# A change to a kernel

A Trainium2 kernel in Tile. Each change is traced through the code before it is run; then its result is given, and at the end why.

## The inputs

From the reference program:

~~~python
D_MODEL = 1024
BATCH = 1
SEQ = 1024
DEPTH = 2
CTX_LEN = 256
GRID_W = 64
MLA_HEADS = 4
QK_NOPE = 64
QK_ROPE = 32
V_DIM = 64
Q_LORA = 256
KV_LORA = 128
ATTN_W = MLA_HEADS * V_DIM
Q_BLOCK = 128
ROPE_BASE = 10000.0
AXIS_DIM = QK_ROPE // 2
AXIS_FREQS = AXIS_DIM // 2
CONV_W = 256
CONV_K = 31
FOURIER_W = 256
FOURIER_GROUPS = 4
FOURIER_GDIM = FOURIER_W // FOURIER_GROUPS
SGU_W = 256
SGU_GROUPS = 4
SGU_GDIM = SGU_W // SGU_GROUPS
CHUNK = 128
MIX_W = ATTN_W + CONV_W + FOURIER_W + SGU_W
Q_OFF = 0
KV_OFF = Q_OFF + Q_LORA
ROPE_OFF = KV_OFF + KV_LORA
CONV_OFF = ROPE_OFF + QK_ROPE
FOUR_OFF = CONV_OFF + 2 * CONV_W
SGU_OFF = FOUR_OFF + FOURIER_W
GATE_OFF = SGU_OFF + 2 * SGU_W
IN_DIM = GATE_OFF + MIX_W
RMS_EPS = 1e-6
LN_EPS = 1e-5
DEPTH_2 = 1
MEM_LEN = 256
A_HEADS = 4
A_QK_DIM = 64
A_V_DIM = 2 * A_QK_DIM
B_HEADS = 4
B_HEAD_DIM = 64
DILATED_PATTERNS = ((128, 1), (512, 4), (2048, 16))
DILATED_BLK = 128
C_HEADS = 4
C_HEAD_DIM = 64
IDX_HEADS = 8
IDX_DIM = 64
def setup_inputs(seed=0):
    out = dict(first_inputs(seed))
    for name, value in second_inputs(seed + 1).items():
        if name != "x":
            out[name + "_2"] = value
    return out
def setup_inputs(seed=0):
    import zlib
    import numpy as np
    out = dict(_drawn_inputs(seed))
    spreads = {}
    factors = {'ctx': 8.0,
     'c_ctx': 3.421,
     'b_ada': 4.029,
     'norm_g': 5.925,
     'q_norm_g': 8.0,
     'w_uq': 3.15,
     'kv_norm_g': 8.0,
     'conv_b': 8.0,
     'conv_ln_g': 8.0,
     'conv_ln_b': 8.0,
     'b_pw': 8.0,
     'b_fourier': 8.0,
     'sgu_ln_g': 8.0,
     'sgu_ln_b': 8.0,
     'b_s': 2.747,
     'lam_q1_2': 6.112,
     'lam_k1_2': 5.173,
     'norm_mem_2': 5.234,
     'norm_memkv_2': 3.687,
     'conv_b_2': 11.74,
     'lam_q2_2': 4.678,
     'lam_k2_2': 3.669}
    for name, (base, spread) in spreads.items():
        noise = np.random.default_rng([zlib.crc32(name.encode()), seed]).standard_normal(out[name].shape)
        drawn = base * np.exp(spread * noise) if base else spread * noise
        out[name] = __import__('jax').numpy.asarray(drawn.astype(out[name].dtype))
    for name, factor in factors.items():
        out[name] = (out[name] * factor).astype(out[name].dtype)
    return out
~~~

## The kernel

This version passes the check below. Parts that the changes do not touch are left out, as marked.

~~~python
import math
from contextlib import ExitStack
import numpy as np
import concourse.bass as bass
import concourse.tile as tile
from concourse import mybir
F32 = mybir.dt.float32
F32R = mybir.dt.float32r
I32 = mybir.dt.int32
BF16 = mybir.dt.bfloat16
AF = mybir.ActivationFunctionType
ALU = mybir.AluOpType
# ... lines 13 to 27 left out
class Body:
    def __init__(self, ctx, tc, I, out, dbg=None):
        self.tc, self.nc, self.I, self.out, self.dbg = tc, tc.nc, I, out, dbg
        e = ctx.enter_context
        self.const = e(tc.tile_pool(name="const", bufs=1))
        self.pg = e(tc.tile_pool(name="pg", bufs=NPAGES))
# ... lines 34 to 40 stand in the diff
    def mm(self, out, a, b, start=True, stop=True):
        self.log.append(self.nc.tensor.matmul(out, a, b, start=start, stop=stop).ins)
    def tr(self, out, src, ident=None):
        self.log.append(self.nc.tensor.transpose(out, src, self.ident if ident is None else ident).ins)
    def load(self, dst, src, ahead=120):
# ... lines 46 to 54 left out
    def page(self, name, dt=F32):
        return self.pg.tile([128, 2048 if dt == BF16 else 1024], dt, name=name, tag="pg")
    def ring(self, name, tag, dt=F32):
        return self.pg.tile([128, 1024], dt, name=name, tag=tag, bufs=RAW if tag == "wr" else PARTS)
    def half(self, name, dt=F32, tag="half", bufs=4, n=512):
        return self.sm.tile([128, n], dt, name=name, tag=tag, bufs=bufs)
    def small(self, name, n=8):
        return self.sm.tile([128, n], F32, name=name, tag=f"s{n}", bufs=3 if n > 32 else 8)
    def bank(self, name, tag="b"):
        return self.ps.tile([128, 512], F32, name=name, tag=tag, bufs=2 if tag == "b" else 1)
    def bank2(self, name):
        return self.ps.tile([128, 1024], F32, name=name, tag="b2", bufs=2)
# ... lines 67 to 73 left out
    def tick(self, n=1):
        for _ in range(n):
            for b in self.back:
                if b:
                    i = b.pop(0)()
                    if i is not None:
                        self.after(i, 1)
    def flush(self):
# ... lines 82 to 87 stand in the diff
        (eng or self.lo_engine()).tensor_tensor(lo, src, hi.bitcast(F32), op=ALU.subtract)
    def plan(self, srcs, parts=True):
        for s in srcs:
            self.queue.append([s, parts, None, None, None])
    def _load(self):
# ... lines 93 to 99 left out
    def _part(self):
# ... lines 101 to 108 left out
        self.split(q[2], q[3], q[4])
    def take(self):
        i = self.taken
        self.taken += 1
        n = len(self.queue)
        while self.parted <= min(i + PARTS - 1, n - 1):
            if self.loaded <= self.parted:
                self._load()
            self._part()
        while self.loaded < min(i + PARTS - 1 + RAW, n):
            self._load()
        q = self.queue[i]
        return (q[3], q[4]) if q[1] else q[2]
    def mm3(self, out, pairs, first=True, last=True):
        mm = self.mm
        n = len(pairs)
        for i, ((ah, al), (bh, bl)) in enumerate(pairs):
            mm(out, al, bh, start=(first and i == 0), stop=False)
            mm(out, ah, bl, start=False, stop=False)
            mm(out, ah, bh, start=False, stop=(last and i == n - 1))
    def rsqrt(self, v, n):
        V = self.nc.vector
        yi = self.sm.tile([128, 24], I32, name="yi", tag="yi", bufs=8)[:, :n]
        t = self.small("nt", 24)[:, :n]
        V.tensor_scalar(yi, v.bitcast(I32), 1, None, op0=ALU.logical_shift_right)
        V.tensor_scalar(yi, yi, -1.0, float(0x5F3759DF), op0=ALU.mult, op1=ALU.add)
        y = yi.bitcast(F32)
        for _ in range(3):
# ... lines 137 to 140 left out
    def ln_stats(self, views):
        V = self.nc.vector
        n = len(views)
        mv = self.small("mv", 8)
        for i, v in enumerate(views):
# ... lines 146 to 149 left out
        ve = self.small("ve")
        V.tensor_scalar(ve[:, :n], m2[:, :n, 1], LN_EPS, None, op0=ALU.add)
        return [mv[:, 2 * i:2 * i + 1] for i in range(n)], self.rsqrt(ve[:, :n], n)
    def setup(self):
        nc, I, c = self.nc, self.I, self.const
        self.ident = c.tile([128, 128], F32, name="ident")
        nc.sync.dma_start(self.ident, I["k_ident"])
        self.ones = c.tile([128, 1], F32, name="ones")
        nc.gpsimd.memset(self.ones, 1.0)
# ... lines 159 to 164 left out
        for i in range(NV // 128):
            r = self.small("vrow", 128)
# ... lines 167 to 169 left out
    def clear(self, x):
        self.nc.gpsimd.tensor_copy(x, self.zero[0:x.shape[0]].to_broadcast(list(x.shape)))
    def new_sum(self):
        return [None]
    def add_square(self, s, x, scale=1.0, eng=None):
        w = x.shape[1]
        sq = self.page("sq")[:, :w]
        self.nc.scalar.activation(sq, x, AF.Square, scale=scale)
        if s[0] is None:
            s[0] = sq
        else:
            (eng or self.nc.vector).tensor_tensor(s[0], s[0], sq, op=ALU.add)
    def add_square_halves(self, s, x, scale=1.0):
        if s[0] is None:
            s[0] = self.page("ssum")
            self.nc.scalar.activation(s[0], x, AF.Square, scale=scale)
            return
        for c in (slice(0, 512), slice(512, 1024)):
            sq = self.half("sqh")
            self.nc.scalar.activation(sq, x[:, c], AF.Square, scale=scale)
            self.nc.vector.tensor_tensor(s[0][:, c], s[0][:, c], sq, op=ALU.add)
# ... lines 191 to 196 left out
    def token_sums(self, s, p, c0):
        n = s.shape[1] // 128
        for i in range(n):
            self.mm(p[:, c0 + i:c0 + i + 1], s[:, i * 128:(i + 1) * 128], self.ones)
    def rstd(self, sums, dims, eps=RMS_EPS):
        p = self.bank("pss")
        v = self.small("ms", 24)
        c = 0
        for s, d in zip(sums, dims):
            n = s.shape[1] // 128
            self.token_sums(s, p, c)
# ... lines 208 to 211 left out
    def spread(self, r, b):
        for i in range(r.shape[1]):
            self.tr(b[:, i * 128:(i + 1) * 128], r[:, i:i + 1].to_broadcast([128, 128]))
        return b
    def rows(self, r, name):
        t = self.page(name)
        self.nc.scalar.copy(t, self.spread(r, self.bank2("pR")))
        return t
    def h_new(self, ctx=False):
        if not ctx:
            return [(self.page("hh", F32R), self.page("hl", F32R)) for _ in range(8)]
        p = [(self.page("hch", F32R), self.page("hcl", F32R)) for _ in range(2)]
        return [tuple(x[:, (k % 4) * 256:(k % 4) * 256 + 256] for x in p[k // 4]) for k in range(8)]
    def normed(self, x, R, dst, scale, shift=None, eng=None):
        V, S = self.nc.vector, self.nc.scalar
# ... lines 227 to 229 left out
        if shift is None:
            V.scalar_tensor_tensor(t, x, scale, R, op0=ALU.mult, op1=ALU.mult)
        else:
            V.tensor_tensor(t, x, R, op=ALU.mult)
            self.turn = not self.turn
            if self.turn:
# ... lines 236 to 238 left out
        self.split(t, *dst, eng)
    def gemm_cm(self, *args, **kw):
        for r in self.gemm_steps(*args, **kw):
            pass
        return r
    def gemm_steps(self, W, h, name, ctx=None, tick=1, order=None):
        m = W[0].shape[2]
        ks = list(order or range(W[0].shape[1]))
        x = c = None
        outs = []
        if h is not None:
            x = self.bank2(name)[:m]
            outs += [(x[:, s], lambda k, s=s: (h[k][0][:, s], h[k][1][:, s]))
                     for s in (slice(0, 512), slice(512, 1024))]
        if ctx is not None:
            c = self.bank(name + "c", "c")[:m, :256]
            outs.append((c, lambda k: ctx[k]))
        for k in ks:
            hi, lo = W[0][:, k, :], W[1][:, k, :]
            for o, v in outs:
                self.mm(o, lo, v(k)[0], start=(k == ks[0]), stop=False)
            for o, v in outs:
                self.mm(o, hi, v(k)[1], start=False, stop=False)
            for o, v in outs:
                self.mm(o, hi, v(k)[0], start=False, stop=(k == ks[-1]))
            if k == ks[-1]:
                self.tick(tick)
            yield x, c
    def gemm_tm(self, out, Ws, h, i, first=True, last=True):
        pairs = []
        for hi, lo in Ws:
            for kk in range(hi.shape[1]):
                a = tuple(v[:, i * 128:(i + 1) * 128] for v in h[len(pairs)])
                pairs.append((a, (hi[:, kk, :], lo[:, kk, :])))
        self.mm3(out, pairs, first, last)
    @staticmethod
    def chunks(w, cols=None):
        v = w.rearrange("(k p) c -> p k c", p=128)
        cols = range(0, w.shape[1], 128) if cols is None else cols
        return [v[:, :, c:c + 128] for c in cols]
    def ada_setup(self):
        nc = self.nc
        r = self.small("crow", 128)[:16]
        nc.sync.dma_start(r, self.I["cc"])
        s = self.small("csil", 128)[:16]
# ... lines 284 to 286 left out
        t = self.small("cst", 16)
# ... lines 288 to 292 left out
        self.split(c, self.cst[:, :, 0:2], self.cst[:, :, 2:4], nc.vector)
# ... lines 294 to 298 left out
    def ada_half(self, l, g, d):
        nc = self.nc
        V = nc.vector
        acc = self.bank("padr")[:4]
        n = 0
        for j in range(4):
            for x in self.take():
                for k in range(2):
                    self.mm(acc, self.cst[:, 2 * j + k, :], x[:, k, :], start=(n == 0), stop=(n == 15))
                    n += 1
        rows = self.half("adarow")[:4]
        nc.scalar.copy(rows, acc)
# ... lines 311 to 314 left out
    def ada_columns(self, l, g, b, j, n):
        V = self.nc.vector
        o = self.ada[l][:, g, :, j:j + n]
        bias = self.col(l * 128 + V_ADA + g * 8 + j, n)[:, None, :].to_broadcast([128, 2, n])
        for r in range(b.shape[1]):
            V.tensor_tensor(o, b[:, r], o if r else bias, op=ALU.add)
        if g == 1:
            V.scalar_tensor_tensor(
                o, o, 1.0, self.col(l * 128 + V_NORM + j, n)[:, None, :].to_broadcast([128, 2, n]),
                op0=ALU.add, op1=ALU.mult)
    def ada_loads(self, g):
        w = self.I["w_ada"][0].rearrange("(k p) c -> p k c", p=128)
        tiles = []
        for k in range(8):
            t = self.page("wada")
            self.load(t, w[:, k, g * 1024:(g + 1) * 1024], 1)
            tiles.append(t)
        return tiles
    def ada_first(self, g, tiles, parts):
        n = 4 if parts else 2
        acc = [self.bank("padf", t)[:n] for t in "cd"]
        for k, t in enumerate(tiles):
            a, W = self.cst32[:, k, :], [t]
            if parts:
                a, W = self.cst[:, k, :], [self.ring("wah", "wh", F32R), self.ring("wal", "wl", F32R)]
                self.split(t, *W, self.nc.vector)
            for i, w in enumerate(W):
                for d in range(2):
                    self.mm(acc[d], a, w[:, d * 512:(d + 1) * 512], start=(k == 0 and i == 0),
                            stop=(k == 7 and i == len(W) - 1))
        rows = self.page("adarow")[:n]
        for d in range(2):
            self.nc.scalar.copy(rows[:, d * 512:(d + 1) * 512], acc[d])
# ... lines 348 to 357 left out
        I = self.I
# ... lines 359 to 383 left out
    def finish(self, i, y, yc):
        hi, lo = self.page("fyh", F32R), self.page("fyl", F32R)
        self.split(y, hi, lo)
# ... lines 387 to 404 left out
        nc, I = self.nc, self.I
# ... lines 406 to 411 left out
    def channel_transform(self, dch, wf):
# ... lines 413 to 415 left out
        A = []
# ... lines 417 to 425 left out
    def layer1(self, l, h, hc, ctx_out, A):
        nc, I = self.nc, self.I
        V, S, G = nc.vector, nc.scalar, nc.gpsimd
# ... lines 429 to 713 left out
    def mla_start(self, l, h, hc, ctx_out):
        I = self.I
        V, S, G = self.nc.vector, self.nc.scalar, self.nc.gpsimd
# ... lines 717 to 766 left out
    def mla(self, l, st, yg, ctx_out):
        nc, I = self.nc, self.I
        V, S, G = nc.vector, nc.scalar, nc.gpsimd
# ... lines 770 to 842 left out
        V.tensor_tensor(rc, pr, rc, op=ALU.mult)
        pw = qproj(3)
        V.tensor_tensor(rsn, pw, rsn, op=ALU.mult)
        G.tensor_tensor(rc, rc, rsn, op=ALU.add)
# ... lines 847 to 851 left out
        for hd in range(4):
# ... lines 853 to 863 left out
        def unit(hd, qv, both, yd):
# ... lines 865 to 874 left out
            for i in range(2):
                if both:
# ... lines 877 to 884 left out
                    S.activation(x, p, AF.Exp, scale=scale, bias=st[:, 4 + i:5 + i],
                                 accum_out=st[:, 6 + i:7 + i])
# ... lines 887 to 890 left out
                S.activation(c, c, AF.Exp, scale=scale, bias=st[:, 4 + i:5 + i],
                             accum_out=st[:, 8 + i:9 + i])
# ... lines 893 to 933 left out
        for hd in range(4):
# ... lines 935 to 945 left out
    def residual(self, y, yc, xsrc, gate, sums, each, order=range(8)):
        V = self.nc.vector
        xs = []
        for m in range(8):
            W = self.take()
# ... lines 951 to 971 left out
    def residual_parts(self, y, xsrc, gate, prior, each, scale, order=range(8)):
        V = self.nc.vector
        h = []
        for m in range(8):
            W = self.take()
# ... lines 977 to 979 left out
            p, _ = self.gemm_cm(W, y, "pres", order=order)
            if gate is None:
# ... lines 982 to 984 left out
            h.append(self.scaled(x, scale(m)))
            each(m, x)
        return h
    def norm_h(self, xs, r, scale, shift=None, between=lambda: None):
        R = self.rows(r[:, :8], "R")
        ctx = r.shape[1] > 8
        S = self.nc.scalar
        h, hc = self.h_new(), None
        if ctx:
            Rc = self.sm.tile([128, 256], F32, name="Rc", tag="avt", bufs=4)
            S.copy(Rc, self.spread(r[:, 8:10], self.bank("pRc", "c"))[:, :256])
# ... lines 996 to 1002 left out
    def to_cm(self, tiles, each):
        w = len(tiles) * 128
        for k in range(8):
            b = (self.bank2 if w > 512 else self.bank)("ptr")[:, :w]
            for i, x in enumerate(tiles):
                self.tr(b[:, i * 128:(i + 1) * 128], x[:, k * 128:(k + 1) * 128])
            each(k, b)
    def tile_sums(self, tiles, ss, j):
        for i, x in enumerate(tiles):
            self.nc.vector.tensor_tensor_reduce(j, x, x, scale=1.0, scalar=0.0, op0=ALU.mult,
                                                op1=ALU.add, accum_out=ss[:, i:i + 1])
    def first(self):
        nc, I = self.nc, self.I
        V, S = nc.vector, nc.scalar
# ... lines 1017 to 1024 left out
        A = self.channel_load(0)
        x0 = [self.dr.tile([1024, 1024], F32, name="x0"), self.dr.tile([256, 1024], F32, name="xc0")]
        ss = self.small("ss", 16)
        tiles = []
        for i in range(10):
# ... lines 1030 to 1032 left out
            tiles.append(t)
        xT = [self.page("xT") for _ in range(8)]
        xcT = [self.page("xcT") for _ in range(2)]
        sq = self.page("sq")
        wa = [self.ada_loads(0)]
        self.tile_sums(tiles, ss, sq)
        V.tensor_scalar(ss[:, :10], ss[:, :10], 1.0 / D, RMS_EPS, op0=ALU.mult, op1=ALU.add)
        r = self.rsqrt(ss[:, :10], 10)
        def put(k, b):
            S.copy(xT[k], b)
        def putc(k, b):
            S.copy(xcT[k // 4][:, (k % 4) * 256:(k % 4) * 256 + 256], b)
        self.to_cm(tiles[:8], put)
        wa.append(self.ada_loads(1))
        self.to_cm(tiles[8:], putc)
# ... lines 1048 to 1056 left out
        A = self.channel_transform(*A)
        self.second_setup()
        y, yc = self.layer1(0, h, hc, True, A)
        A = self.channel_load(1)
# ... lines 1061 to 1080 left out
        A = self.channel_transform(*A)
        y, _ = self.layer1(1, h, hc, False, A)
# ... lines 1083 to 1089 left out
        V.tensor_tensor(gg, self.col(W_FG, 8), self.col(W_MIX, 8), op=ALU.mult)
# ... lines 1091 to 1093 left out
        r2 = self.small("r2", 16)
        for i in range(2):
            self.token_sums(s[i][0], p, 8 * i)
        V.tensor_scalar(r2[:, 0:8], p[:, 0:8], 1.0 / D, RMS_EPS, op0=ALU.mult, op1=ALU.add)
        r = self.rsqrt(r2[:, 0:8], 8)
        m2 = self.small("m2", 16)
# ... lines 1100 to 1106 left out
    def second_setup(self):
# ... lines 1108 to 1111 left out
        for i in range(3):
            w = 384
            oh = self.half("oh")[:32, :w]
            nc.scalar.dma_start(oh, self.I["k_oh"][:, i * w:(i + 1) * w])
            ad = self.half("ad")[:12, :w]
            nc.scalar.dma_start(ad, self.I["k_badd"][:, i * w:(i + 1) * w])
            p = self.bank("pgd")[:12, :w]
            self.mm(p, rb, oh)
# ... lines 1120 to 1130 left out
    def scores(self, qs, kk, L, name, mask=None):
        n, w = self.cut(L)
        p = self.bank2(name)
        for c in range(n):
            o = p[:, c * 512:c * 512 + w]
            self.mm(o, qs, kk[1][:, c * w:(c + 1) * w], start=True, stop=False)
            self.mm(o, qs, kk[0][:, c * w:(c + 1) * w], start=False, stop=mask is None)
            if mask is not None:
                self.mm(o, self.far, mask[:, c * w:(c + 1) * w], start=False, stop=True)
        return p.rearrange("p (c w) -> p c w", w=512)[:, :n, :w]
    def lam(self):
        nc = self.nc
        V, S = nc.vector, nc.scalar
        t = self.half("lam")
        nc.scalar.dma_start(t[:, :256], self.rows_bcast(self.I["lam"], 0, 256))
        r = self.small("lamr")
        for i in range(2):
            V.tensor_tensor_reduce(t[:, 256:320], t[:, i * 128:i * 128 + 64],
                                   t[:, i * 128 + 64:i * 128 + 128], scale=1.0, scalar=0.0,
                                   op0=ALU.mult, op1=ALU.add, accum_out=r[:, i:i + 1])
# ... lines 1151 to 1154 left out
    def second_plan(self):
        I = self.I
# ... lines 1157 to 1160 left out
        self.plan(self.chunks(w, [c for c0, _, n, _ in self.QK for c in range(c0, c0 + n, 128)]))
# ... lines 1162 to 1167 left out
    def second(self, h, x2, r2):
        nc, I = self.nc, self.I
        V, S, G = nc.vector, nc.scalar, nc.gpsimd
        p, _ = self.gemm_cm(self.take(), h, "pik")
# ... lines 1172 to 1175 left out
        for e in range(2):
            r = slice(64 * e, 64 * e + 64)
            S.copy(ik[0][r], t[0:64])
# ... lines 1179 to 1181 left out
        S.copy(iwr[0:8], p[64:72])
# ... lines 1183 to 1188 left out
        rr = self.small("rr")
        V.tensor_tensor(rr, r2[:, 8:16], r2[:, 8:16], op=ALU.mult)
        V.tensor_tensor(iw, iw, rr[:, :, None].to_broadcast([128, 8, 8]), op=ALU.mult)
        iq = []
        for j in range(4):
            p, _ = self.gemm_cm(self.take(), h, "piq")
            for e in range(2):
                q = self.page("iq", F32R)
                r, o = slice(64 * e, 64 * e + 64), slice(64 - 64 * e, 128 - 64 * e)
                S.copy(q[r], p[r])
                V.tensor_tensor(q[o], p[r], q[r].bitcast(F32), op=ALU.subtract)
                iq.append(q)
        tri = self.small("tri", 128)
        nc.sync.dma_start(tri, I["k_tri"])
        place = {2: (0, 0), 4: (0, 384), 3: (1, 0), 5: (2, 0), 6: (3, 0), 7: (4, 0)}
        scp = [self.page("scr") for _ in range(5)]
        wide = [self.page("sel", BF16) for _ in range(4)]
        mplace = {7: (0, 0), 6: (0, 1024), 5: (1, 0), 4: (1, 768), 3: (1, 1408), 2: (2, 0)}
        cmask = {i: wide[a][:, o:o + 128 * (i + 1)] for i, (a, o) in mplace.items()}
        upto = wide[2][:, 384:1408]
        V.scalar_tensor_tensor(upto[:, :128], tri, 0.0, self.ident, op0=ALU.is_lt, op1=ALU.add)
        G.tensor_copy(upto[:, 128:], self.ones.to_broadcast([128, 896]))
        junk = [wide[3][:, e * 1024:(e + 1) * 1024] for e in range(2)]
        def select(i, act):
# ... lines 1213 to 1216 left out
            st = self.small("sel", 8)
# ... lines 1218 to 1220 left out
            def count(c, sub=False):
                if act and not sub:
                    return S.activation(J, x, AF.Sign, bias=c, accum_out=cnt)
                return V.tensor_scalar(junk[0][:, :L], x, c, 0.0, op0=ALU.is_ge, op1=ALU.add,
                                       accum_out=cnt)
            yield count(self.zero)
# ... lines 1227 to 1233 left out
            for k in range(30, -1, -1):
                yield count(st[:, 6:7])
# ... lines 1236 to 1242 left out
            if act:
                V.tensor_scalar(m, c, -1.0, None, op0=ALU.mult)
                V.scalar_tensor_tensor(v, m, 1.5 * 2.0 ** -24, m, op0=ALU.mult, op1=ALU.add)
                yield count(v, True)
# ... lines 1247 to 1254 left out
            yield V.tensor_scalar(junk[0][:, :L], x, v, 0.0, op0=ALU.is_gt, op1=ALU.add,
                                  accum_out=cnt)
            V.tensor_scalar(r, cnt, -1.0, 256.0, op0=ALU.mult, op1=ALU.add)
            for _ in range(REST):
                yield None
            et = self.half("et", BF16, n=1024)
            for a in range(0, i + 1, 4):
                n = min(4, i + 1 - a)
                b = self.bank("pet")
                for k in range(n):
                    self.tr(b[:, k * 128:(k + 1) * 128], eq[:, (a + k) * 128:(a + k + 1) * 128])
                S.copy(et[:, a * 128:(a + n) * 128], b[:, :n * 128])
            yield None
            for a in range(0, L, 512):
                e = min(L, a + 512)
                p = self.bank("prank", "cd"[a // 512])
                for k in range(e // 128):
                    o = max(a, 128 * k)
                    self.mm(p[:, o - a:e - a], et[:, k * 128:(k + 1) * 128],
                            upto[:, o - 128 * k:e - 128 * k], start=(k == 0), stop=(k == e // 128 - 1))
                V.scalar_tensor_tensor(eq[:, a:e], p[:, :e - a], r, eq[:, a:e], op0=ALU.is_gt,
                                       op1=ALU.mult)
            yield V.scalar_tensor_tensor(cmask[i], x, v, eq, op0=ALU.is_lt, op1=ALU.add)
        qk = self.dr.tile([4096, 1024], F32, name="qk")
        qk2 = qk.rearrange("(e r) c -> r e c", e=2)
        vd = self.dr.tile([1024, 1024], F32, name="vd")
        jobs = [(r0 + j * 128, sc) for _, r0, n, sc in self.QK for j in range(n // 128)]
        def project(tick):
            r0, sc = jobs.pop(0)
            for p, _ in self.gemm_steps(self.take(), h, "pqk2", tick=tick):
                yield
            t, hi = self.page("qkt"), self.page("qkh", F32R)
            S.activation(t, p, AF.Copy, scale=sc)
            G.tensor_tensor(t, t, R2, op=ALU.mult)
            S.copy(hi, t)
            lo = t.bitcast(F32R)
            G.tensor_tensor(lo, t, hi.bitcast(F32), op=ALU.subtract)
            nc.sync.dma_start(qk2[r0:r0 + 128, 0, :], hi.bitcast(F32))
            nc.sync.dma_start(qk2[r0:r0 + 128, 1, :], t)
            yield
        for i in (7, 6, 5, 4, 3, 2):
# ... lines 1296 to 1301 left out
            for hd in range(8):
                next(job)
# ... lines 1304 to 1310 left out
            V.tensor_tensor(sc[:, L - 128:], sc[:, L - 128:], tri, op=ALU.add)
            act = i in ACT
            g = select(i, act)
            self.back[act].extend([lambda g=g: next(g)] * ((36 if act else 35) + REST))
            next(job)
# ... lines 1316 to 1322 stand in the diff
        def stack_q(row):
            q = self.page("qs", F32R)
            for e in range(2):
                self.load(q[64 * e:64 * e + 64].bitcast(F32), qk2[row:row + 64, e, :])
            return q
# ... lines 1328 to 1335 left out
        def ready_qk(hd):
# ... lines 1337 to 1343 left out
            if hd < 4:
                maps.append((stack_q(rows[1][0]), stack_k(rows[1][1], self.page)))
            return maps, strip
        def ready_v(hd):
            c0, n = (hd * 128, 128) if hd < 4 else (512 + (hd - 4) * 64, 64)
            raw = (self.page if n == 128 else self.half)("vraw")
            raw = raw.rearrange("p (t c) -> p t c", c=n)
            self.load(raw, vd.rearrange("(t p) c -> p t c", p=128)[:, :, c0:c0 + n])
            if n == 128:
                return lambda: raw
            return lambda: beside(raw, hd)
        def beside(raw, hd):
            v = self.page("v2", F32R).rearrange("p (t e c) -> p t e c", t=8, e=2)
            e = hd % 2
# ... lines 1358 to 1363 stand in the diff
                p = self.bank("pv2", "cd"[i // 2 % 2])
                for e in range(2):
                    self.gemm_tm(p[:, e * 256:(e + 1) * 256], W, h, i + e)
                self.tick(TK // 2)
                t = self.half("vt2")
                for e in range(2):
                    c = slice(e * 256, (e + 1) * 256)
                    S.activation(t[:, c], p[:, c], AF.Copy, scale=r2[:, 8 + i + e:9 + i + e])
# ... lines 1372 to 1379 stand in the diff
            n, w = self.cut(L)
            bias = strip[:, L - 1::-1] if L < 1024 else strip[:, ::-1]
            b3 = bias.rearrange("p (c w) -> p c w", w=w)
            st = self.small("cst")
            P = []
            for m, (q, kk) in enumerate(maps):
                p = self.scores(q[:, i * 128:(i + 1) * 128], kk, L, "psc",
                                mask[i] if mask is not None and i >= 2 else None)
                t = self.page("P")[:, :L]
                V.tensor_tensor_reduce(t.rearrange("p (c w) -> p c w", w=w), p, b3, scale=1.0,
                                       scalar=3e38, op0=ALU.add, op1=ALU.min,
                                       accum_out=st[:, m:m + 1])
                S.activation(t, t, AF.Exp, scale=-1.0, bias=st[:, m:m + 1],
                             accum_out=st[:, 2 + m:3 + m])
                P.append(t)
            return P, st
        both = []
        def pav(i):
            if not both:
                both.append(self.bank("pav", "d"))
            return both[0][:, i % 2 * 256:i % 2 * 256 + 256]
        def unit_a(data, i, o, hs):
            P, st = weights(data, i, None)
            V.tensor_copy(hs[:, i:i + 1], st[:, 2:3])
# ... lines 1404 to 1406 left out
            yield
            pt = self.page("pth")
            for a in range(0, i + 1, 4):
                n = min(4, i + 1 - a)
                pb = self.bank("ppt")
                for k in range(n):
                    self.tr(pb[:, k * 128:(k + 1) * 128], P[0][:, (a + k) * 128:(a + k + 1) * 128])
                S.copy(pt[:, a * 128:(a + n) * 128], pb[:, :n * 128])
            po = pav(i)
# ... lines 1416 to 1427 stand in the diff
            Ps = []
            for i in (2 * b, 2 * b + 1):
                P, st = weights(data, i, mask)
                V.tensor_copy(hs[:, 2 * i + e:2 * i + e + 1], st[:, 2:3])
                Ps.append(P[0])
            yield
            pt = []
            for a in range(0, nk, 4):
# ... lines 1436 to 1438 left out
                for d in range(2):
                    pb = self.bank("ppt")
                    for k in range(kn):
                        none = a + k > 2 * b + d
                        self.tr(pb[:, k * 128:(k + 1) * 128], self.zero.to_broadcast([128, 128]) if none else
                                Ps[d][:, (a + k) * 128:(a + k + 1) * 128])
                    self.split(pb.rearrange("p (k c) -> p k c", c=128)[:, :kn, :],
                               *(x[:, :kn, d * 128:(d + 1) * 128] for x in p3), V)
                pt += [tuple(x[:, k, :] for x in p3) for k in range(kn)]
            po = pav(b)
            for k, (ph, pl) in enumerate(pt):
                v = data[2][:, k]
                self.mm(po, v, pl, start=(k == 0), stop=False)
                self.mm(po, v, ph, start=False, stop=(k == nk - 1))
            r, z = slice(64 * e, 64 * e + 64), slice(64 - 64 * e, 128 - 64 * e)
            t = self.sm.tile([128, 256], F32, name="avt", tag="avt", bufs=4)
            S.copy(t[r], po[z])
            V.tensor_tensor(o[r, b * 256:(b + 1) * 256], po[r], t[r], op=ALU.add)
            yield
        y = []
        yd = [self.dr.tile([1024, 1024], F32, name=f"yd{i}") for i in range(2)]
        def to_y(o):
            t = (self.page("yh", F32R), self.page("yl", F32R))
            self.split(o, *t, G)
            j = len(y)
            y.append(t)
            if j < 7:
# ... lines 1466 to 1488 stand in the diff
                    c = (4 * g + i) * 128
# ... lines 1490 to 1496 stand in the diff
            work += [(hd, i, i == order[0], i == order[-1]) for i in order]
        acc, open_, ends = {}, [], []
        def second_half():
# ... lines 1500 to 1506 stand in the diff
                if hd + 1 < 12:
                    data[hd + 1] = ready_qk(hd + 1) + (ready_v(hd + 1),)
                if hd < 4 or hd % 2 == 0:
                    acc[hd] = (self.page("oA"), self.small("hs", 16))
                else:
                    acc[hd] = acc[hd - 1]
            o, hs = acc[hd]
            if hd < 4:
                u = unit_a(data[hd], i, o, hs)
            else:
                u = unit_bc(data[hd], cmask if hd >= 8 else None, i, o, hd % 2, hs)
            self.tick(TA)
# ... lines 1519 to 1521 left out
            if step >= KV0 and (step - KV0) % KV == 0:
                next(kv, None)
            next(u)
            open_.append((hd, u, last))
            if len(open_) > (LA_A if hd < 4 else LA_BC):
# ... lines 1527 to 1547 stand in the diff
        up, dn = self.chunks(I["w_up"]), I["w_down"].rearrange("(f p) c -> p f c", p=128)
        for f in range(22):
            self.plan([up[f], up[22 + f]] + ([dn[:, f - 1:f, :]] if f else []))
        self.plan([dn[:, 21:22, :]])
        x3 = self.dr.tile([1024, 1024], F32, name="x3")
# ... lines 1553 to 1564 left out
        y = self.memory(h, mem, r)
# ... lines 1566 to 1569 left out
    def memory_kv(self):
        nc, I = self.nc, self.I
        V, S = nc.vector, nc.scalar
        kd = [self.dr.tile([1024, 256], F32, name=f"mk{i}") for i in range(2)]
        vd = [self.dr.tile([256, 1024], F32, name=f"mv{i}") for i in range(2)]
        yield kd, vd
        tiles = []
        for i in range(2):
            t = self.page("mem")
# ... lines 1579 to 1585 stand in the diff
            V.tensor_scalar(t, t, r[:, i:i + 1], None, op0=ALU.mult)
        mT = self.h_new(True)
        def put(k, b):
            hi, lo = mT[k]
            S.activation(hi, b, AF.Copy, scale=self.col(W_MKV + k))
            V.scalar_tensor_tensor(lo, b, self.col(W_MKV + k), hi.bitcast(F32), op0=ALU.mult,
# ... lines 1592 to 1601 stand in the diff
                nc.sync.dma_start(kd[i][m * 128:(m + 1) * 128, :],
# ... lines 1603 to 1619 stand in the diff
        kd, vd = mem
        kT, vm = [], []
        for i in range(2):
            kT.append([self.page("mk", F32R) for _ in range(2)])
            vm.append([self.page("mv", F32R) for _ in range(2)])
            for j in range(2):
                self.load(kT[i][j].bitcast(F32).rearrange("p (k c) -> p k c", c=256),
                          kd[i].rearrange("(k p) c -> p k c", p=128)[:, 4 * j:4 * j + 4, :])
                self.load(vm[i][j].bitcast(F32), vd[i][j * 128:(j + 1) * 128, :])
        y = [None] * 8
        rs = self.small("rs", 16)
        for i, f in enumerate((0.0625, -0.0625)):
            V.tensor_scalar(rs[:, 8 * i:8 * i + 8], r, f, None, op0=ALU.mult)
        def project(hd):
            q = []
            for m in range(2):
                p, _ = self.gemm_cm(self.take(), h, "pmq")
                t = (self.page("mqh", F32R), self.page("mql", F32R))
                self.split(p, *t, V)
                q.append(t)
            return q
        def weights(hd, q, g):
            p = self.bank2("pms")
            p3 = p.rearrange("p (t c) -> p t c", c=256)
            for i in range(4):
                t0 = g * 512 + i * 128
                self.mm3(p3[:, i, :], [
# ... lines 1647 to 1649 left out
            st = self.small("mst", 16)
# ... lines 1651 to 1653 left out
            for i in range(4):
                S.activation(P[:, i * 256:(i + 1) * 256], p3[:, i, :], AF.Exp,
                             scale=rs[:, 4 * g + i:4 * g + i + 1], bias=st[:, 4 + i:5 + i], accum_out=st[:, 8 + i:9 + i])
# ... lines 1657 to 1661 left out
        def values(hd, P, g):
            ph = self.page("pth", F32R)
            pl = self.page("ptl", F32R)
            for k in range(2):
# ... lines 1666 to 1668 left out
                s = slice(k * 512, (k + 1) * 512)
                self.split(b, ph[:, s], pl[:, s], V)
            for m in range(2):
                b = self.bank("pmo", "cd"[m])
                c0 = hd * 256 + m * 128
                self.mm3(b, [(tuple(x[k][:, c0:c0 + 128] for x in vm),
                              (ph[:, k * 512:(k + 1) * 512], pl[:, k * 512:(k + 1) * 512]))
                             for k in range(2)])
                s = slice(g * 512, (g + 1) * 512)
                self.split(b, *(x[:, s] for x in y[2 * hd + m]), V)
        q = project(0)
        for hd in range(4):
# ... lines 1681 to 1688 left out
    def ffn(self, h, x4, r):
        nc, I = self.nc, self.I
        V, S, G = nc.vector, nc.scalar, nc.gpsimd
        R = self.rows(r, "R4")
        x = []
        def up(f):
            t = []
            for v in range(2):
                j = f + v * 22
                p, _ = self.gemm_cm(self.take(), h, "pup")
# ... lines 1699 to 1705 left out
                t.append(c)
                yield
            S.activation(t[0], t[0], AF.Silu)
            G.tensor_tensor(t[0], t[0], t[1], op=ALU.mult)
            g = (self.page("gh", F32R), self.page("gl", F32R))
            self.split(t[0], *g, V)
            yield g
        def down(g):
            w = self.take()
            for m in range(8):
                for d in range(2):
                    p = self.bank("pdn", "bcbd"[(2 * m + d) % 4])
                    s = slice(d * 512, (d + 1) * 512)
                    self.mm3(p, [(tuple(t[:, 0, m * 128:(m + 1) * 128] for t in w),
# ... lines 1720 to 1722 left out
        for f in range(22):
            u = up(f)
            next(u)
            if f == 0:
                for m in range(8):
                    x.append(self.page("x"))
                    self.load(x[m], x4[m * 128:(m + 1) * 128, :])
            next(u)
            if prev is not None:
                down(prev)
            prev = next(u)
# ... lines 1734 to 1736 left out
        for i in range(8):
# ... lines 1738 to 1740 left out
            xt.append(self.page("xt"))
            S.copy(xt[i], b)
        w = self.take()
        ss = self.small("fss", 16)
        for i in range(8):
            b = self.bank2("pfin")
            for d in range(2):
                s = slice(d * 512, (d + 1) * 512)
                self.mm3(b[:, s], [(tuple(t[:, i * 128:(i + 1) * 128] for t in prev),
                                    tuple(t[:, 0, s] for t in w))])
            V.tensor_tensor(xt[i], xt[i], b, op=ALU.add)
            sq = self.page("sq")
            S.activation(sq, xt[i], AF.Square, accum_out=ss[:, i:i + 1])
            if i % 2 == 0:
                continue
            v = ss[:, i - 1:i + 1]
# ... lines 1757 to 1762 left out
def build(ctx, tc, I, out, dbg=None, stop=None):
# ... lines 1764 to 1767 left out
    if t is not None and stop is None:
        b.second(*t)
def constants():
# ... lines 1771 to 1778 left out
    S = np.stack([-s, s], 2).reshape(1024, 32)
# ... lines 1780 to 1783 left out
    for i in range(2):
        o = slice(64 * i, 64 * i + 64)
# ... lines 1786 to 1801 left out
    mult = (n <= 128).astype(int) + ((n % 4 == 0) & (n <= 512)) + (n % 16 == 0)
# ... lines 1803 to 1806 left out
def layout(i):
# ... lines 1808 to 1853 left out
    o["mem"] = a["mem_2"][0]
# ... lines 1855 to 1865 left out
    I = {n: nc.dram_tensor(n + "_dram", v.shape, mybir.dt.from_np(v.dtype), kind="ExternalInput").ap()
         for n, v in arrays.items()}
# ... lines 1868 to 1872 left out
~~~

## The check

Each version is built for the chip and then run in the instruction-level simulator with its race detector on. The run must end, and the outputs must be finite and agree with the reference within bounds. A version can fail by a data race, a semaphore race, a deadlock, NaN or inf, wrong values, a read of memory that it has not written, or a refusal by the build. The simulator fills memory that was never written with NaN and refuses most reads of bytes that still belong to an earlier tile. Tile gives a tile its slot at its first write; tiles of one tag take their slots in the order in which the code first writes them, while other ready work may be reordered; a deadlock over slots is found when the kernel is built.

## Change 1, to the kernel above

~~~diff
--- before.py
+++ after.py
@@ -34,7 +34,7 @@
         self.sm = e(tc.tile_pool(name="sm", bufs=8))
         self.ps = e(tc.tile_pool(name="ps", bufs=4, space=PSUM))
         self.dr = e(tc.tile_pool(name="dr", bufs=1, space=DRAM))
-        self.flip, self.turn = 0, False
+        self.flip, self.turn, self.pool = 0, False, False
         self.log = []
         self.queue, self.taken, self.loaded, self.parted = [], 0, 0, 0
         self.back = [], []
@@ -82,6 +82,8 @@
         self.tick(max(len(b) for b in self.back))
     def lo_engine(self):
         self.flip += 1
+        if self.pool:
+            return self.nc.gpsimd
         return self.nc.gpsimd if self.flip % 2 else self.nc.vector
     def split(self, src, hi, lo, eng=None):
         self.nc.scalar.copy(hi, src)
@@ -1316,7 +1318,7 @@
         while jobs:
             for _ in project(TK):
                 pass
-        LA_A, LA_BC, END = 3, 2, 2
+        LA_A, LA_BC = 3, 2
         nlam = self.lam()
         sub = self.const.tile([128, 1], F32, name="sub")
         V.tensor_scalar(sub, self.col(W_SUB), 1.0 - (0.8 - 0.6), None, op0=ALU.mult)
@@ -1358,6 +1360,10 @@
             self.split(raw, v[:, :, e, :], v[:, :, 1 - e, :], G)
             return v
         data = {0: ready_qk(0)}
+        kv = self.memory_kv()
+        mem = next(kv)
+        next(kv)
+        next(kv)
         for v0 in range(0, 1024, 256):
             W = [self.take(), self.take()]
             for i in range(0, 8, 2):
@@ -1372,8 +1378,7 @@
                 nc.sync.dma_start(vd[i * 128:(i + 2) * 128, v0:v0 + 256].rearrange(
                     "(e p) c -> p e c", p=128), t.rearrange("p (e c) -> p e c", e=2))
         data[0] += (ready_v(0)(),)
-        kv = self.memory_kv()
-        mem = next(kv)
+        self.pool = True
         def weights(data, i, mask):
             maps, strip, _ = data
             L = 128 * (i + 1)
@@ -1416,12 +1421,7 @@
             for k in range(i + 1):
                 self.mm(po[:, :128], data[2][:, k, :], pt[:, k * 128:(k + 1) * 128], start=(k == 0),
                         stop=(k == i))
-            s = slice(i * 128, (i + 1) * 128)
-            S.copy(o[:, s], po[:, :128])
-            sq = self.small("sqa", 128)
-            S.activation(sq, o[:, s], AF.Square)
-            self.mm(po[:, 128:129], sq, self.ones)
-            V.tensor_copy(hs[:, 8 + i:9 + i], po[:, 128:129])
+            S.copy(o[:, i * 128:(i + 1) * 128], po[:, :128])
             yield
         def unit_bc(data, mask, b, o, e, hs):
             nk = 2 * b + 2
@@ -1466,23 +1466,33 @@
                 for d, x in zip(yd, t):
                     nc.sync.dma_start(d[j * 128:(j + 1) * 128, :], x.bitcast(F32))
         def end_a(o, hs):
+            sq = self.page("sqa")
+            S.activation(sq, o, AF.Square)
             t = self.small("ea", 24)
             V.reciprocal(t[:, 0:8], hs[:, 0:8])
             V.tensor_tensor(t[:, 8:16], t[:, 0:8], t[:, 0:8], op=ALU.mult)
-            V.tensor_tensor(t[:, 8:16], t[:, 8:16], hs[:, 8:16], op=ALU.mult)
+            yield
+            p = self.bank("psa")
+            self.token_sums(sq, p, 0)
+            V.tensor_tensor(t[:, 8:16], t[:, 8:16], p[:, 0:8], op=ALU.mult)
             V.tensor_scalar(t[:, 8:16], t[:, 8:16], 1.0 / 128, RMS_EPS, op0=ALU.mult, op1=ALU.add)
             r = self.rsqrt(t[:, 8:16], 8)
             V.tensor_tensor(t[:, 16:24], r, t[:, 0:8], op=ALU.mult)
+            yield
             for g in range(2):
                 R = self.spread(t[:, 16 + 4 * g:20 + 4 * g], self.bank("pRa"))
                 s = slice(g * 512, (g + 1) * 512)
                 V.scalar_tensor_tensor(o[:, s], o[:, s], sub, R, op0=ALU.mult, op1=ALU.mult)
+            yield
             to_y(o)
+            yield
         def end_bc(o, hs):
             t = self.small("eb", 16)
             V.reciprocal(t, hs)
             wide = self.page("wide")
-            S.copy(wide.rearrange("p (t c) -> p t c", c=64), t[:, :, None].to_broadcast([128, 16, 64]))
+            G.tensor_copy(wide.rearrange("p (t c) -> p t c", c=64), t[:, :, None].to_broadcast([128, 16, 64]))
+            yield
+            yield
             for g in range(2):
                 R = self.bank("pRb")
                 for i in range(4):
@@ -1490,7 +1500,9 @@
                     self.tr(R[:, i * 128:(i + 1) * 128], wide[:, c:c + 128])
                 s = slice(g * 512, (g + 1) * 512)
                 V.tensor_tensor(o[:, s], o[:, s], R, op=ALU.mult)
+            yield
             to_y(o)
+            yield
         work = []
         for hd in range(12):
             order = (7, 0, 6, 1, 5, 2, 4, 3) if hd < 4 else (3, 0, 2, 1)
@@ -1500,7 +1512,7 @@
             hd, u, last = open_.pop(0)
             next(u)
             if last and (hd < 4 or hd % 2):
-                ends.append([END, hd])
+                ends.append((end_a if hd < 4 else end_bc)(*acc[hd]))
         step = 0
         for hd, i, first, last in work:
             if first:
@@ -1527,21 +1539,19 @@
                 second_half()
             if last and hd < 11:
                 data[hd + 1] = data[hd + 1][:2] + (data[hd + 1][2](),)
-            for x in ends:
-                x[0] -= 1
-            while ends and ends[0][0] <= 0:
-                hd = ends.pop(0)[1]
-                (end_a if hd < 4 else end_bc)(*acc[hd])
+            ends = [x for x in ends if next(x, 0) is None]
         for _ in kv:
             pass
         while open_:
             second_half()
-        for _, hd in ends:
-            end_bc(*acc[hd])
+        for x in ends:
+            for _ in x:
+                pass
         for j in range(7):
             y[j] = (self.page("yh", F32R), self.page("yl", F32R))
             for d, x in zip(yd, y[j]):
                 self.load(x.bitcast(F32), d[j * 128:(j + 1) * 128, :])
+        self.pool = False
         self.plan(self.chunks(I["w_out_2"]))
         self.plan(self.chunks(I["w_mq"]))
         self.plan(self.chunks(I["w_mo"]))
@@ -1579,7 +1589,10 @@
             self.load(t, I["mem"][i * 128:(i + 1) * 128, :])
             tiles.append(t)
         ss = self.small("mss")
-        self.tile_sums(tiles, ss, self.page("sq"))
+        sq = self.page("sq")
+        for i in range(2):
+            S.activation(sq, tiles[i], AF.Square, accum_out=ss[:, i:i + 1])
+        yield
         V.tensor_scalar(ss[:, :2], ss[:, :2], 1.0 / D, RMS_EPS, op0=ALU.mult, op1=ALU.add)
         r = self.rsqrt(ss[:, :2], 2)
         for i, t in enumerate(tiles):
@@ -1592,10 +1605,14 @@
                                    op1=ALU.subtract)
         yield
         self.to_cm(tiles, put)
+        both = self.bank("pm", "c")
         for m in range(8):
-            for k, (_, p) in enumerate(self.gemm_steps(self.take(), None, "pmk", mT, tick=0)):
-                if k % 4 == 0:
-                    yield
+            W = self.take()
+            p = both[:, m % 2 * 256:m % 2 * 256 + 256]
+            for a in range(2):
+                yield
+                self.mm3(p, [(tuple(w[:, k, :] for w in W), mT[k]) for k in range(4 * a, 4 * a + 4)],
+                         a == 0, a == 1)
             t = self.half("mkt", F32R)
             self.split(p, t[:, :256], t[:, 256:], V)
             for i in range(2):
@@ -1603,17 +1620,17 @@
                                   t[:, i * 256:(i + 1) * 256].bitcast(F32))
         for v0 in range(0, 1024, 256):
             W = [self.take(), self.take()]
-            p = self.bank("pmv", "c")
+            p = both
             for i in range(2):
                 for a in range(2):
                     yield
                     self.gemm_tm(p[:, i * 256:(i + 1) * 256], W[a:a + 1], mT[4 * a:4 * a + 4], i,
                                  a == 0, a == 1)
-            t = [self.half("mvt", F32R) for _ in range(2)]
-            self.split(p, *t, V)
-            for d, x in zip(vd, t):
-                nc.sync.dma_start(d[:, v0:v0 + 256].rearrange("(e p) c -> p e c", p=128),
-                                  x.bitcast(F32).rearrange("p (e c) -> p e c", e=2))
+                t = self.half("mvt", F32R)
+                self.split(p[:, i * 256:(i + 1) * 256], t[:, :256], t[:, 256:], V)
+                for j, d in enumerate(vd):
+                    nc.sync.dma_start(d[i * 128:(i + 1) * 128, v0:v0 + 256],
+                                      t[:, j * 256:(j + 1) * 256].bitcast(F32))
     def memory(self, h, mem, r):
         nc, I = self.nc, self.I
         V, S = nc.vector, nc.scalar
~~~

### Trace

1. Hunks in order.
 - `__init__`: new attribute `self.pool`.
 - `lo_engine`: returns GpSimd while `self.pool` is true.
 - `LA_A, LA_BC = 3, 2`: the name `END` goes.
 - `kv = self.memory_kv()` and three `next` calls move ahead of the V projection; `self.pool = True` follows it.
 - `unit_a`: the square, the one-column matmul into `po[:, 128:129]` and the write of `hs[:, 8+i]` go.
 - `end_a`, `end_bc`: become generators; a page `sqa`, a bank `psa` (tag b), and `wide` written by GpSimd.
 - `second_half` and the loop: `ends` holds generators; the tail drains them; `self.pool = False`.
 - `memory_kv`: ScalarE squares with `accum_out`, one more yield, one bank `both` (tag c) for all K and V products, `mvt` stored per `i`.

2. `lo_engine`. GpSimd cannot read PSUM, as the Trainium skill states under PSUM. Does any split without an engine have a PSUM source while the flag is up? In the window, `_part` calls `self.split(q[2], q[3], q[4])` on loaded raw tiles, which are DMA destinations and so SBUF. `unit_bc` passes `V`, `beside` and `to_y` pass `G`, the `mkt` and `mvt` splits pass `V`. The flag falls before `self.plan(self.chunks(I["w_out_2"]))`. Closed.

3. `END`. Its printed uses were the constant, `ends.append([END, hd])` and nothing else; both are edited. Closed.

4. The early `next(kv)` calls. The first yields `kd, vd`. The second loads two `mem` pages, writes `ss[:, 0:1]` and `ss[:, 1:2]`, and stops. The third forms `ss[:, :2]` into `r`, scales the tiles, defines `put` and stops before `self.to_cm`. None calls `take()`, so the V projection's `W = [self.take(), self.take()]` still gets its own queue entries, and the kv weights come later as before. The generator's `vd` is its own local, so the store to the outer `vd` is unaffected. `sq` is overwritten by the second Square on the same engine, and nothing reads it. Each `accum_out` sums 1024 elements, matching the later `1.0 / D`.

5. Which step first writes bank c? Before: the call at KV0 ended before `to_cm`; the call at KV0+KV did `to_cm` and the first `pmk` matmul. After: the call at KV0 does `to_cm`, takes W and yields before `mm3`; the call at KV0+KV makes the first write into `both`. The first use of c is at the same step.

6. Can another c tile be wanted while `both` lives? `prank` uses `"cd"[a // 512]` and is issued by `self.tick(TA)` if selections are still queued. `pv2` also uses c, but the whole V loop precedes the first write of `both`. The old `pmk` was already held at every yield (written at k = 0, finished after the k = 4 yield), and `pmv` likewise, but each was released between products, where the new tile is held for all 32 resumptions. A late `prank` would therefore wait longer. A hard cycle needs a selection still unfinished at KV0+KV. Tag d gives a partial bound: `pav` takes d from the first attention unit on and is used to the last, so a `prank` with L above 512 must precede it, or head 8 would wait on a mask that waits on `pav`. Selections 7 to 4 are therefore done by then. Selections 3 and 2 use only c; REST, TA, KV0 and the member list of ACT are left out. This stays open as a possible slot deadlock.

7. Arithmetic in `both`. m = 0: `p = both[:, 0:256]`; a = 0 runs k 0..3 with start on the first; a = 1 runs k 4..7 with stop on the last. Operands: `w[:, k, :]` is [128,128], `mT[k]` is a pair of [128,256], so the output is [128,256]. m = 1 uses columns 256:512, m = 2 returns to 0:256, m = 7 ends in 256:512. Does the start of m = 1 spoil m = 0? Per the Trainium skill's PSUM page, `first_mm` clears the bank's bits but not data, and m = 0 is already complete. No two groups are open together: the a = 1 yields fall inside a group, but no other group enters this bank. The same holds for the V part: i = 0 with a = 0, 1, then i = 1.

8. PE writes one half while ScalarE and VectorE read the other half of the same bank. Would that collide? Both halves are one tile, and Tile orders same-bank accesses by two engines within a tensor. The rewrite of columns 0:256 at m = 2 also waits for the m = 0 split. Closed.

9. `mvt`: hi goes to `t[:, :256]`, lo to `t[:, 256:]`; j = 0 stores hi to `vd[0]`, j = 1 lo to `vd[1]`, rows `i*128`, columns `v0`. This is the same image as the old `(e p) c` store with e = i. Trip v0 = 768, i = 1 ends at row 256, column 1024, in bounds.

10. `end_a`. `acc` for heads below 4 is a fresh page `oA`; all eight units copy 128 columns each, and the generator is created after the last `next(u)`, so Square reads 1024 written columns. `token_sums(sq, p, 0)` does eight fp32 matmuls into columns 0..7 with `self.ones`; column i is the sum over channels of token block i, which is what `hs[:, 8+i]` held. Later starts clear bits, not columns already written. `hs[:, 8:16]` is no longer written; is it read? `V.reciprocal(t[:, 0:8], hs[:, 0:8])` is the only remaining read in this path. `V.tensor_tensor(..., p[:, 0:8])` has one PSUM input, legal.

11. `end_bc`. It reads all of `hs`, 16 columns; odd heads trigger it, and `2*i+e` over two heads and eight i fills them. `G.tensor_copy` has SBUF on both sides. The transposes of `wide` come two resumptions later and are ordered by Tile.

12. The loop. `next(x, 0) is None` keeps a generator that yielded and drops one that returned. `second_half` reads the cell `ends`, so rebinding is seen. Each end reaches `to_y` on its fourth resumption, while ends arrive about eight steps apart, so `y` keeps order: four A heads, then four pairs. The last pair may finish in the tail loop; that drains before `for j in range(7)`, and `y[7]` stays resident.

13. Slots. Two `mem` pages live through the V projection, `sqa` and `o` live a few steps longer. NPAGES is left out, so no total can be formed. `t` in `end_a` (tag s24, eight slots) spans one `rsqrt`, which needs one more slot of that tag; this closes.

14. Weighing. No wrong value, illegal operand or unordered access was found. What remains is slot pressure: page count, and tag c held by `both` if selections 3 or 2 still tick after KV0+KV. The riskiest access is the reuse of one bank by `both`; the accumulate order in `mm3(p, ..., a == 0, a == 1)` and same-tensor bank ordering close its values. The forecast is a pass, with a slot deadlock as the leading alternative.

Verdict before the run: it passes the check (chance of passing: 79 in 100).

### Result

The version deadlocked.

~~~text
DeadlockException: Deadlock detected!
Tile prank_16141 (needed by I-16142, InstMatmult from kernel.py::42) is waiting for a slot of tag 'c' of pool 'ps' (bufs=1); all of that tag's slots are held by pm_15211.
Tile wh_16717 (needed by I-16719, InstTensorCopy from kernel.py::89) is waiting for a slot of tag 'wh' (without tag= or offset=, a tile's tag is its name) of pool 'pg' (bufs=3); all of that tag's slots are held by wh_16477, wh_16483, wh_16713.
Tile wr_19144 (needed by I-19145, InstDMACopy from kernel.py::99) is waiting for a slot of tag 'wr' (without tag= or offset=, a tile's tag is its name) of pool 'pg' (bufs=3); all of that tag's slots are held by wr_16487, wr_19132, wr_19138.
Tile psc_16659 (needed by I-16660, InstMatmult from kernel.py::42) is waiting for a slot of tag 'b2' of pool 'ps' (bufs=2); all of that tag's slots are held by psc_16613, psc_16619.
Tile ppt_16680 (needed by I-16681, InstMatmult from kernel.py::44) is waiting for a slot of tag 'b' of pool 'ps' (bufs=2); all of that tag's slots are held by ppt_16630, ppt_16636.
If the tiles on a line above must be live at the same time, raise bufs= for their tag or give some of them another tag.
  line 1886, in kernel: with tile.TileContext(nc) as tc, ExitStack() as ctx:
~~~

## Trying a fix

Step 6 left this open: `pm_15211` is `both`, the sole tag c bank, kept for all 32 resumptions, and `prank_16141` waits for it. The wh, wr, b2 and b lines likely follow behind the unfinished mask. Each product must own and release its bank, in K and V alike.

~~~diff
--- before.py
+++ after.py
@@ -1606,8 +1606,7 @@
         yield
         self.to_cm(tiles, put)
-        both = self.bank("pm", "c")
         for m in range(8):
             W = self.take()
-            p = both[:, m % 2 * 256:m % 2 * 256 + 256]
+            p = self.bank("pm", "c")[:, :256]
             for a in range(2):
                 yield
@@ -1621,12 +1620,11 @@
         for v0 in range(0, 1024, 256):
             W = [self.take(), self.take()]
-            p = both
             for i in range(2):
+                p = self.bank("pmv", "c")[:, :256]
                 for a in range(2):
                     yield
-                    self.gemm_tm(p[:, i * 256:(i + 1) * 256], W[a:a + 1], mT[4 * a:4 * a + 4], i,
-                                 a == 0, a == 1)
+                    self.gemm_tm(p, W[a:a + 1], mT[4 * a:4 * a + 4], i, a == 0, a == 1)
                 t = self.half("mvt", F32R)
-                self.split(p[:, i * 256:(i + 1) * 256], t[:, :256], t[:, 256:], V)
+                self.split(p, t[:, :256], t[:, 256:], V)
                 for j, d in enumerate(vd):
                     nc.sync.dma_start(d[i * 128:(i + 1) * 128, v0:v0 + 256],
~~~

Each tag c tile now spans one yield, and its weights are taken before its first write, so a `prank` that falls between the two halves waits for no later `take()`. The 256 columns and the start and stop flags stay right. Consecutive products now wait for the split of the one before. The main risk is a second slot cycle, in pages or parts, that the first one hid; NPAGES and the step constants are left out. Chance of passing: 84 in 100.

The patched version passed the check.

The run bears out that the single holder was the fault: with one bank per product no deadlock remains, and the outputs agree; the patched version was not run on a chip. It cures the fault for the check. It gives up the two-half bank. The try's "Consecutive products now wait for the split of the one before" names no new wait: the two halves lay in one bank of one tile, where Tile already orders TensorE's writes against the split's reads. That the other waits stood behind the mask was a guess, and the K and V hunks were not tested apart.

## Why change 1 failed

A slot returns only when every accessor of its tile has run, and the printed `bufs=2 if tag == "b" else 1` gives tag `c` one slot. A tile of a one-slot tag kept over many yields shuts out whatever tile of that tag `self.tick(TA)` emits between them. Before the change, `pmk` and `pmv` let `c` go after each K product and each `v0` trip, so a selection's `prank` waited for at most the K product or `v0` trip then open.

On a chip. The build stops while the instructions are being ordered, so no program exists and nothing reaches a chip.

The trace in hindsight. Step 6 found the pair, `prank` against `both`, and its longer hold, then left it open "as a possible slot deadlock"; step 14 still forecast a pass. It softened the point to "would therefore wait longer", without following what the longer hold means for a single slot: `prank` needs all of the later `both` products to be done. The bound from `pav` covered only selections with L above 512, which also use `d`; it left out selections 3 and 2, which use only `c`, as the step itself grants.

Its remark that the old `pmk` was "already held at every yield" was true, and it saw that the old tiles were released between products, which is what let `prank` in. Its "`pmv` likewise" was not true: the first yield of each v0 trip stood before the first write into `pmv`, so no product held `c` there. The patched version keeps the yields. It restores the release between K products, and in V it releases after each `i`, where the old code released once in a `v0` trip.

To carry over. When several short-lived tiles of a bufs=1 tag are merged into one tile that lives across generator yields, list every other user of that tag that interleaved work can emit between its first write and last read.
